# A change to a kernel

A Trainium2 kernel in Tile. Each change is traced through the code before it is run; then its result is given, and at the end why.

## The inputs

From the reference program:

~~~python
D_MODEL = 1024
BATCH = 1
SEQ = 1024
DEPTH = 2
N_REC_LAYERS = (DEPTH + 1) // 2
N_ATT_LAYERS = DEPTH // 2
D_A = D_MODEL // 2
A_HEADS = 4
A_BLOCK = D_A // A_HEADS
CONV_WIDTH = 4
CONV_PAD = (2, 1)
RGLRU_C = 8.0
D_B = D_MODEL // 2
B_HEADS = 4
B_DK = D_B // B_HEADS
B_DV = D_B // B_HEADS
CHUNK = 32
REC_IN = 2 * D_A + 5 * D_B
REC_SPLITS = (D_A, 2 * D_A, 2 * D_A + D_B, 2 * D_A + 2 * D_B, 2 * D_A + 3 * D_B, 2 * D_A + 4 * D_B)
HEAD_DIM = 64
N_Q_HEADS = D_MODEL // HEAD_DIM
N_KV_HEADS = 4
GROUP = N_Q_HEADS // N_KV_HEADS
WINDOW = 128
QBLOCK = 128
ROPE_THETA = 10000.0
QKV_OUT = (N_Q_HEADS + 2 * N_KV_HEADS) * HEAD_DIM
D_FF = 4 * D_MODEL
EPS = 1e-6
kernel_name = "hybrid_rglru_hgrn2_swa_encoder"
_first_inputs = setup_inputs
_narrow_inputs = setup_inputs
~~~

The reference program's inputs, by name, type and shape:

~~~text
x: float32 [1, 1024, 1024]
norm_g: float32 [2, 4, 1024]
rec_w_in: float32 [1, 1024, 3584]
rec_conv_w: float32 [1, 4, 512]
rec_conv_b: float32 [1, 512]
rg_w_r: float32 [1, 2, 4, 128, 128]
rg_b_r: float32 [1, 2, 512]
rg_w_i: float32 [1, 2, 4, 128, 128]
rg_b_i: float32 [1, 2, 512]
rg_lambda: float32 [1, 2, 512]
hgrn_lb_logits: float32 [2, 1, 512]
hgrn_norm_g: float32 [1, 512]
rec_w_out: float32 [1, 1024, 1024]
att_w_qkv: float32 [1, 1024, 1536]
att_sinks: float32 [1, 16]
att_w_o: float32 [1, 1024, 1024]
mlp_w1: float32 [2, 1024, 4096]
mlp_w2: float32 [2, 4096, 1024]
~~~

## The kernel

This version passes the check below. Parts that the changes do not touch are left out, as marked.

~~~python
from contextlib import ExitStack, contextmanager
import concourse.bass as bass
import concourse.tile as tile
from concourse import mybir
from concourse.masks import make_identity
from concourse._compat import with_exitstack
F32 = mybir.dt.float32
F32R = mybir.dt.float32r
BF16 = mybir.dt.bfloat16
U32 = mybir.dt.uint32
AF = mybir.ActivationFunctionType
ALU = mybir.AluOpType
AX = mybir.AxisListType
PSUM = bass.MemoryType.PSUM
DRAM = bass.MemoryType.DRAM
P = 128
D = 1024
S = 1024
KT = D // P
NB = S // P
DFF = 4 * D
EPS = 1e-6
DA = D // 2
DB = D // 2
HEADS = 4
HD = 64
NQ = 16
NKV = 4
GRP = NQ // NKV
TINY = 2.0 ** -60
ATT_ORDER = ("K00 Q010 Q000 K01 Q011 Q001 V00 !U00 !U01 !U02 V01 !U03 Q100 !U06 Q110 !U04 "
# ... lines 32 to 34 left out
REC_ORDER = ("X0 X1 L0 X2 A3 L1 X3 G0 L2 L3 V0 Q1 Q0 Z1 "
             "Z0 S0 z0 s0 z1 !O0 V1 S1 s1 Z3 Q2 G1 !O1 V2 "
             "Z2 G2 S2 z2 s2 !O2 z3 V3 Q3 S3 G3 s3 O3")
TABLES = {
# ... lines 39 to 42 left out
    AF.Ln: "natural_log_exp_and_others",
    AF.Sqrt: "sqrt_and_others",
}
@with_exitstack
def trunk_kernel(ctx, tc, x, norm_g, rec_w_in, rec_conv_w, rec_conv_b, rg_w_r, rg_b_r, rg_w_i,
# ... lines 48 to 50 left out
    V, A, G, T, Y = nc.vector, nc.scalar, nc.gpsimd, nc.tensor, nc.sync
    cst = ctx.enter_context(tc.tile_pool(name="cst", bufs=1))
    xp = ctx.enter_context(tc.tile_pool(name="xp", bufs=8))
    yp = ctx.enter_context(tc.tile_pool(name="yp", bufs=8))
    wp = ctx.enter_context(tc.tile_pool(name="wp", bufs=2))
    dr = ctx.enter_context(tc.tile_pool(name="dr", bufs=1, space=DRAM))
    ident = cst.tile([P, P], F32, name="ident")
    make_identity(nc, ident)
    psum = ctx.enter_context(tc.tile_pool(name="psum", bufs=1, space=PSUM))
    mm_state = {"n": 0, "att": False}
    def mm_ps(tag="mm"):
        if tag == "mm":
            mm_state["n"] += 1
            tag = "m0" if mm_state["att"] else f"m{mm_state['n'] % 2}"
        elif tag == "s":
            tag = "m1"
        return psum.tile([P, 512], F32, tag=tag, name=tag, bufs=4 if tag == "aux" else 2)
    @contextmanager
    def phase(name, **kw):
        with tc.tile_pool(name=name, bufs=1, **kw) as pool:
            mm_state["att"] = name == "att"
            yield pool
    def split(hi, lo, src, eng=None):
        A.activation(hi, src, AF.Copy)
        (eng or V).tensor_tensor(lo, src, hi, op=ALU.subtract)
    def load_split(dram_view, shape, pool, tag, bufs):
        raw = wp.tile(shape, F32, tag="raw", name="raw")
        Y.dma_start(raw, dram_view)
        both = pool.tile(shape[:1] + [2] + shape[1:], F32R, tag=tag, name=tag + "hl", bufs=bufs)
        hi, lo = both[:, 0], both[:, 1]
        split(hi, lo, raw, G if mm_state.get('pool_lo') else None)
        return hi, lo
    ahead = {}
    def load_w1(w, c0):
        if (id(w.tensor), c0, w.offset) in ahead:
            return ahead.pop((id(w.tensor), c0, w.offset))
        return load_split(w[:, c0:c0 + P].rearrange("(k p) c -> p k c", p=P), [P, KT, P], wp, "w1", 3)
    def prefetch(jobs):
        for w, c0 in jobs:
            ahead[id(w.tensor), c0, w.offset] = load_w1(w, c0)
    def proj(xt, w, half, fine=False):
        xh, xl = xt
        wh, wl = w
        o = mm_ps()
        nw = 256 if fine else 512
        for c0 in range(0, 512, nw):
# ... lines 97 to 102 left out
        return o
    def run_slabs(xt, jobs, fine=False):
        for hf in range(2):
            for w, evac in jobs:
                evac(hf, proj(xt, w, hf, fine))
    def rsqrt_mean(pool, ss, n, cnt, tag, act):
        def small(t):
            return pool.tile([P, n], F32, tag=tag + t, name=t, bufs=3)
        ms, y, e, r = (small(t) for t in "myer")
        V.tensor_scalar(ms, ss, 1.0 / cnt, EPS, op0=ALU.mult, op1=ALU.add)
        act(y, ms, AF.Ln)
        act(y, y, AF.Exp, scale=-0.5)
        V.tensor_tensor(e, y, y, op=ALU.mult)
        V.tensor_tensor(e, e, ms, op=ALU.mult)
        V.tensor_scalar(e, e, -0.5, 1.5, op0=ALU.mult, op1=ALU.add)
        V.tensor_tensor(r, y, e, op=ALU.mult)
        return r
    def rsqrt_neg2(pool, src, tag, junk=None):
        def small(t):
            return pool.tile([P, 1], F32, tag=tag + t, name=t, bufs=3)
        if junk is None:
            junk = pool.tile([P, D], BF16, tag="junk", name="junk", bufs=1)
        ss, ms, sq, y, e, r = (small(t) for t in "amsyer")
        A.activation(junk, src, AF.Square, accum_out=ss)
        V.tensor_scalar(ms, ss, 1.0 / D, EPS, op0=ALU.mult, op1=ALU.add)
        mm_state["sqrt"] = A.activation(sq, ms, AF.Sqrt)
        V.reciprocal(y, sq)
        V.scalar_tensor_tensor(e, y, ms[:, 0:1], y, op0=ALU.mult, op1=ALU.mult)
        V.scalar_tensor_tensor(r, e, -3.0, y, op0=ALU.add, op1=ALU.mult)
        return r
    def x_tile(name, dt=F32R):
        return xp.tile([P, 4, 512], dt, tag="x", name=name)
    class Acts:
        def __init__(self, strassen):
            self.strassen = strassen
            self.h, self.l, self.f = ([[None, None], [None, None]] for _ in range(3))
        def __iter__(self):
            return iter((self.h, self.l))
        def blocks(self, sh):
            for i in range(2):
                if not (self.strassen and sh):
                    self.h[i][sh], self.l[i][sh] = x_tile(f"xh{i}{sh}"), x_tile(f"xl{i}{sh}")
                if self.strassen:
                    self.f[i][sh] = x_tile(f"xf{i}{sh}", F32)
    def load_g(pool, layer, j):
        g = pool.tile([P, D], F32, tag="g", name="g", bufs=2)
        Y.dma_start(g, norm_g[layer, j, :].partition_broadcast(P))
        V.tensor_scalar(g, g, -0.5, None, op0=ALU.mult)
        return g
    def normed(pool, hb, g, hg):
        r = rsqrt_neg2(pool, hb, "rp", hg)
        V.scalar_tensor_tensor(hg, hb, r[:, 0:1], g, op0=ALU.mult, op1=ALU.mult)
    def turned(hg, i):
        pt = mm_ps("aux")
        for k in range(4):
            T.transpose(pt[:, k * P:(k + 1) * P], hg[:, (4 * i + k) * P:(4 * i + k + 1) * P], ident)
        return pt.rearrange("p (k c) -> p k c", k=4)
    def block_cols(b):
        return slice((b % 4) * P, (b % 4) * P + P)
    def prep(hg, xt, b):
        sh, blk = b // 4, block_cols(b)
        if b % 4 == 0:
            xt.blocks(sh)
        for i in range(2):
            p4 = turned(hg, i)
            hi, lo = xt.h[i][sh][:, :, blk], xt.l[i][sh][:, :, blk]
            A.activation(hi, p4, AF.Copy)
            V.tensor_tensor(lo, p4, hi, op=ALU.subtract)
            if xt.strassen:
                A.activation(xt.f[i][sh][:, :, blk], p4, AF.Copy)
    def g2_block(b, hids, ws, evac):
        n3 = 3 * len(hids)
        for c in range(2):
            o = mm_ps()
            n = 0
            for (hh, hl), (wh, wl) in zip(hids, ws):
                for p_, q_ in ((hh, wh), (hh, wl), (hl, wh)):
                    T.matmul(o, p_[:, b * P:(b + 1) * P], q_[:, c * 512:(c + 1) * 512],
                             start=(n == 0), stop=(n == n3 - 1))
                    n += 1
            ins = evac(slice(c * 512, (c + 1) * 512), o)
        return ins
    def make_tail(pool, acc, h_src, h_dst, layer, j_post, nxt, nbuf, mb):
        g_post = load_g(pool, layer, j_post)
        state = {}
        if nxt is not None:
            state["g"] = load_g(pool, *nxt)
            state["xt"] = Acts(nxt[1] == 2)
        def add_norm(b, after):
            m = acc[b]
            hb = pool.tile([P, D], F32, tag="hb", name="hb", bufs=nbuf)
            Y.dma_start(hb, h_src[b * P:(b + 1) * P, :])
            mg = pool.tile([P, D], F32, tag="mg", name="mg", bufs=mb)
            G.tensor_tensor(mg, m, g_post, op=ALU.mult)
            r = rsqrt_neg2(pool, m, "rt")
            ins = V.scalar_tensor_tensor(hb, mg, r[:, 0:1], hb, op0=ALU.mult, op1=ALU.add)
            if after is not None and nxt is None:
                tc.add_manual_dep(ins.ins, after.ins.name,
                                  mybir.DependencyInfo(mybir.DependencyClass.NoSync, mybir.DependencyReason.DATA),
                                  reason="evacuate the next block first")
            Y.dma_start(h_dst[b * P:(b + 1) * P, :], hb)
            if nxt is not None:
                normed(pool, hb, state["g"], m)
        def turn(b):
            if nxt is not None:
                prep(acc[b], state["xt"], b)
        return add_norm, turn, state
    def out_proj(ys, w, h_src, h_dst, layer, nxt, pre):
        hid = {}
        def two(k):
            t = xp.tile([P, 2, S], F32R, tag="x", name=f"hx{k}")
            hid[k] = (t[:, 0, :], t[:, 1, :])
            split(*hid[k], ys[k])
        def load_wo(k, pool, tag, bufs):
            return load_split(w[k * P:(k + 1) * P, :], [P, D], pool, tag, bufs)
        def copy(sl, o):
            return A.activation(acc[b][:, sl], o, AF.Copy)
        def add(sl, o):
            return V.tensor_tensor(acc[b][:, sl], o, acc[b][:, sl], op=ALU.add)
        for k in range(4):
            two(k)
        acc = {b: yp.tile([P, D], F32, tag="y", name=f"acc{b}") for b in range(4, NB)}
        ws = [load_wo(k, wp, "w1", 3) for k in range(3)] + [load_wo(3, xp, "x", 8)]
        for b in range(4, NB):
            g2_block(b, [hid[k] for k in range(4)], ws, copy)
        with phase("op") as pool:
            for k in (4, 5):
                two(k)
            for k in (6, 7):
                hid[k] = tuple(pool.tile([P, S], F32R, tag="hid", name=f"hid{v}", bufs=4) for v in "hl")
                split(*hid[k], ys[k])
            ws += [load_wo(k, pool, "wo", 4) for k in range(4, KT)]
            acc.update({b: yp.tile([P, D], F32, tag="y", name=f"acc{b}") for b in range(4)})
            add_norm, turn, st = make_tail(pool, acc, h_src, h_dst, layer, 1, nxt, 3, 2)
            for b in range(NB):
                if b < 4:
                    ins = g2_block(b, [hid[k] for k in range(KT)], ws, copy)
                else:
                    ins = g2_block(b, [hid[k] for k in range(4, KT)], ws[4:], add)
                if b >= 1:
                    add_norm(b - 1, ins)
                if b == 3:
                    prefetch(pre)
                if b == 4:
                    turn(0)
                if 4 <= b < 7:
                    turn(b - 3)
            add_norm(NB - 1, None)
        return st["xt"], acc
    n_pair = DFF // (2 * P)
    chunk_pairs = [range(1, 5), range(5, 8), range(8, 11), range(11, 14)]
    first_pair, last_pairs = 0, (14, 15)
    hid_d = {2 * p + e: dr.tile([P, S], F32, name=f"hid{2 * p + e}") for p in (first_pair, *last_pairs) for e in range(2)}
    hs_d = [{i: dr.tile([len(ps), P, 512], F32, name=f"hs{c}_{i}") for i in range(1, 8)}
            for c, ps in enumerate(chunk_pairs)]
    place = {p: (c, p - ps[0]) for c, ps in enumerate(chunk_pairs) for p in ps}
    def mlp(xt, hgs, layer, h_src, h_dst, nxt, pre):
        w1, w2 = mlp_w1[layer], mlp_w2[layer]
        f32 = lambda t: t.bitcast(F32)
        def strassen_in(pool):
            raws, ops, sums = {}, {}, {}
            def load(p):
                if p < 2:
                    t = pool.tile([P, KT, 2 * P], F32, tag="x" + "hl"[p] + "_7", name="raw2")
                else:
                    t = xp.tile([P, KT, 2 * P], F32, tag="x", name="raw2")
                Y.dma_start(t, w1[:, 2 * p * P:2 * (p + 1) * P].rearrange("(k p) c -> p k c", p=P))
                raws[p] = [t[:, :, 0:P], t[:, :, P:2 * P]]
            def put(p, i, hl):
                ops[p, i] = hl
            def pre_a(p):
                wh, wl = load_w1(w1, 2 * p * P)
                put(p, 1, (wh[:, 0:4], wl[:, 0:4]))
                put(p, 2, (wh[:, 4:8], wl[:, 4:8]))
            def quarters(p):
                r1, r2 = raws[p]
                return r1[:, 0:4], r1[:, 4:8], r2[:, 0:4], r2[:, 4:8]
            def sums1(p):
                a11, a12, a21, a22 = quarters(p)
                t = wp.tile([P, 2, 4, P], F32, tag="raw", name="s12")
                sums[p, 5], sums[p, 6] = t[:, 0], t[:, 1]
                V.tensor_tensor(t[:, 0], a21, a22, op=ALU.add)
                V.tensor_tensor(t[:, 1], t[:, 0], a11, op=ALU.subtract)
            def sums2(p):
                a11, a12, a21, a22 = quarters(p)
                t = wp.tile([P, 4, P], F32, tag="raw", name="s4")
                sums[p, 3] = t
                V.tensor_tensor(t, a12, sums[p, 6], op=ALU.subtract)
                V.tensor_tensor(a21, a11, a21, op=ALU.subtract)
            def lead_sums(p):
                a11, a12, a21, a22 = quarters(p)
                t = wp.tile([P, 4, P], F32, tag="raw", name="s1")
                sums[p, 5], sums[p, 6], sums[p, 3] = t, a11, a12
                V.tensor_tensor(t, a21, a22, op=ALU.add)
                V.tensor_tensor(a21, a11, a21, op=ALU.subtract)
                V.tensor_tensor(a11, t, a11, op=ALU.subtract)
                V.tensor_tensor(a12, a12, a11, op=ALU.subtract)
            def half(p, e, i, j):
                t = wp.tile([P, 2, KT, P], F32R, tag="w1", name="w1hl", bufs=3)
                h, l = t[:, 0], t[:, 1]
                split(h, l, raws[p][e])
                put(p, i, (h[:, 0:4], l[:, 0:4]))
                put(p, j, (h[:, 4:8], l[:, 4:8]))
            def sum_op(p, i):
                t = pool.tile([P, 2, 4, P], F32R, tag="ws", name="ws", bufs=3)
                split(t[:, 0], t[:, 1], sums.pop((p, i)))
                put(p, i, (t[:, 0], t[:, 1]))
# ... lines 310 to 326 left out
            def act_tiles(i):
                acts[i] = tuple(pool.tile([P, 4, 512], F32R, tag=f"x{v}_{i}", name=f"x{v}_{i}") for v in "hl")
            b11, b21 = xt.f[0][0], xt.f[1][0]
            def turn_far(b):
                blk = block_cols(b)
                h3, l3 = (t[:, :, blk] for t in acts[3])
                p4 = turned(hgs[b], 0)
                V.tensor_tensor(t1[:, :, blk], p4, b11[:, :, blk], op=ALU.subtract)
                p4 = turned(hgs[b], 1)
                A.activation(h3, p4, AF.Copy)
                V.tensor_tensor(l3, p4, h3, op=ALU.subtract)
                V.tensor_tensor(t2[:, :, blk], p4, t1[:, :, blk], op=ALU.subtract)
            def product(o, p, i, first, last):
                (ah, al), (bh, bl) = ops.pop((p, i)), acts[i]
                n = 0
                for k in range(4):
                    for a, b in ((ah, bh), (ah, bl), (al, bh)):
                        T.matmul(o, a[:, k, :], b[:, k, :], start=(first and n == 0), stop=(n == 11),
                                 skip_group_check=not first)
                        n += 1
            banks, temps, outs = {}, {}, {}
            half_s = (slice(0, 512), slice(512, 1024))
            def relu2(p, h, s, src):
                c = outs[p][h][:, half_s[s]]
                A.activation(c, c if src is None else src, AF.Relu)
                A.activation(c, c, AF.Square)
            def p1(p):
                banks[p, "a"] = mm_ps("aux")
                product(banks[p, "a"], p, 1, True, False)
                t = temps[p] = yp.tile([P, S], F32, tag="y", name="u")
                A.activation(t[:, half_s[0]], banks[p, "a"], AF.Copy)
            def p2(p):
                product(banks[p, "a"], p, 2, False, True)
                outs[p] = [yp.tile([P, S], F32, tag="y", name="hid0")]
                relu2(p, 0, 0, banks.pop((p, "a")))
            def store(p):
                t = temps[p]
                u2, u3 = t[:, half_s[0]], t[:, half_s[1]]
                c = lambda h, s: outs[p][h][:, half_s[s]]
                if p not in place:
                    for h in (1, 0):
                        Y.dma_start(hid_d[2 * p + h], outs[p][h])
# ... lines 369 to 371 left out
                s1, s2, s4 = u2, u3, yp.tile([P, 512], F32, tag="y", name="s4")
# ... lines 373 to 378 left out
            def side_by_side(p, i):
                t = temps[p]
                u2, u3 = t[:, half_s[0]], t[:, half_s[1]]
                c = lambda h, s: outs[p][h][:, half_s[s]]
                o = banks[p] if i == 4 else mm_ps({3: "m1", 5: "m0", 6: "aux", 7: "m1"}[i])
                banks[p] = o
                product(o, p, i, i != 4, True)
                if i == 3:
                    A.activation(c(0, 1), o, AF.Copy)
                elif i == 5:
                    outs[p].append(yp.tile([P, S], F32, tag="y", name="hid1"))
# ... lines 390 to 403 left out
            def rest(p, slot):
# ... lines 405 to 407 left out
                if slot == 1:
                    banks[p, "b"] = mm_ps("aux")
                    product(banks[p, "b"], p, 6, True, True)
                    V.tensor_tensor(u2, banks.pop((p, "b")), u2, op=ALU.add)
                elif slot == 3:
                    banks[p, "c"] = mm_ps("m0")
                    product(banks[p, "c"], p, 7, True, False)
                    V.tensor_tensor(u3, banks[p, "c"], u2, op=ALU.add)
                elif slot == 4:
                    banks[p, "d"] = mm_ps("m1")
                    product(banks[p, "d"], p, 5, True, False)
                    outs[p].append(yp.tile([P, S], F32, tag="y", name="hid1"))
                    V.tensor_tensor(c(1, 1), banks[p, "d"], u3, op=ALU.add)
                elif slot == 5:
                    product(banks[p, "c"], p, 4, False, True)
                    V.tensor_tensor(c(1, 0), banks.pop((p, "c")), u2, op=ALU.add)
                    relu2(p, 1, 1, None)
                elif slot == 6:
                    product(banks[p, "d"], p, 3, False, True)
                    V.tensor_tensor(c(0, 1), banks.pop((p, "d")), u2, op=ALU.add)
                    relu2(p, 1, 0, None)
# ... lines 429 to 495 left out
        acc = []
        def plain(js, tiles, first, tail, fill):
            add_norm, turn = tail or (None, None)
            hs, ws = [tiles[j][0] for j in js], [tiles[j][1] for j in js]
            def evac(sl, o):
                dst = acc[b][:, sl]
                if first:
                    return A.activation(dst, o, AF.Copy)
                return V.tensor_tensor(dst, o, dst, op=ALU.add)
# ... lines 505 to 515 left out
        def split_in_place(h, l):
            A.activation(h, f32(l), AF.Copy)
            V.tensor_tensor(l, f32(l), h, op=ALU.subtract)
        def plain_hid(j, t):
            h, l = t[:, 0], t[:, 1]
            Y.dma_start(f32(l), hid_d[j])
            return h, l
        def plain_w2(j, t):
            raw = wp.tile([P, D], F32, tag="raw", name="raw")
            Y.dma_start(raw, w2[j * P:(j + 1) * P, :])
            split(t[:, 0], t[:, 1], raw)
            return t[:, 0], t[:, 1]
        def hl_tile(pool, tag, **kw):
            return pool.tile([P, 2, S], F32R, tag=tag, name=tag + "hl", **kw)
        ORDER = (1, 6, 2, 7, 5, 4, 3)
        def strassen_out(pool):
            qt = pool.tile([P, 4, 512], F32, tag="f", name="q", bufs=6)
            seq = [(c, i) for c in range(len(chunk_pairs)) for i in ORDER]
            src, ops = {}, {}
            def tile_n(where, tag, dt, name, n, **kw):
                return where.tile([P, 4, 512], dt, tag=tag, name=name, **kw)[:, 0:n]
            def fetch(k):
                c, i = seq[k]
                ps = chunk_pairs[c]
                n = len(ps)
                l = tile_n(xp, "x", F32R, "hidl", n)
                Y.dma_start(f32(l), hs_d[c][i].rearrange("n p c -> p n c"))
                ops[k] = [l]
                if i == 1:
                    rows = w2[2 * ps[0] * P:2 * (ps[-1] + 1) * P, :].rearrange("(n e p) d -> e p n d", e=2, p=P)
                    for name, e, d in (("11", 0, 0), ("12", 0, 1), ("22", 1, 1), ("21", 1, 0)):
                        t = src[c, name] = tile_n(pool, "f", F32, "b" + name, n, bufs=6)
                        Y.dma_start(t, rows[e][:, :, d * 512:(d + 1) * 512])
            def prep(k):
                c, i = seq[k]
                n = len(chunk_pairs[c])
                b = lambda name: src[c, name]
                if i == 6:
                    t2 = src[c, "t2"] = tile_n(pool, "f", F32, "t2", n, bufs=6)
                    V.tensor_tensor(b("12"), b("12"), b("11"), op=ALU.subtract)
                    V.tensor_tensor(t2, b("22"), b("12"), op=ALU.subtract)
                l = ops[k][0]
                h = tile_n(xp, "x", F32R, "hidh", n)
                split_in_place(h, l)
                wh = tile_n(wp, "w1", F32R, "w2h", n, bufs=3)
                wl = tile_n(xp, "x", F32R, "w2l", n)
                split(wh, wl, b({1: "11", 6: "t2", 2: "21", 7: "11", 5: "12", 4: "21", 3: "22"}[i]))
                ops[k] = (h, l, wh, wl)
                if i == 6:
                    V.tensor_tensor(b("11"), b("t2"), b("11"), op=ALU.subtract)
                if i == 2:
                    V.tensor_tensor(b("21"), b("21"), b("t2"), op=ALU.subtract)
# ... lines 568 to 590 left out
            def finish():
                for m in range(4):
                    q = qt[:, m, :]
                    V.tensor_tensor(acc[m][:, 512:1024], acc[m][:, 512:1024], q, op=ALU.add)
                for m in range(4):
                    t = acc[4 + m].rearrange("p (e c) -> p e c", e=2)
                    q = qt[:, m:m + 1, :].to_broadcast([P, 2, 512])
                    V.tensor_tensor(t, t, q, op=ALU.add)
# ... lines 599 to 601 left out
        with phase("mlp2", reuse_waits="tile") as pool:
# ... lines 603 to 610 left out
            acc += [yp.tile([P, D], F32, tag="y", name=f"acc{b}") for b in range(NB)]
# ... lines 612 to 616 left out
            def last_ops(j):
                hids[j] = plain_hid(j, hl_tile(pool, "f", bufs=6))
                split_in_place(*hids[j])
                i = js.index(j)
                tiles[j] = hids[j], plain_w2(j, hl_tile(wp, "w1", bufs=3) if i < 2 else hl_tile(pool, "f", bufs=6))
# ... lines 622 to 636 left out
    def rec_mix(xt, r):
        w_in = rec_w_in[r]
        ys = [yp.tile([P, S], F32, tag="y", name=f"y{i}") for i in range(KT)]
        with phase("rec") as pool:
            def small(name, n):
                return pool.tile([P, n], F32, name=name)
            def h512(name, bufs=1):
                return pool.tile([P, 512], F32, tag=name, name=name, bufs=bufs)
            def t4(name, bufs=1, shape=(P, S)):
                return pool.tile(list(shape), F32, tag=name, name=name, bufs=bufs)
# ... lines 647 to 700 left out
            for d in range(2):
                m = pool.tile([P, P], F32, name=f"msk{d}")
# ... lines 703 to 708 left out
            for d in range(2):
                for hf in range(2):
                    a_ = pool.tile([P, 4, P], F32, name=f"att{d}{hf}")
# ... lines 712 to 715 left out
            def link(ins):
                if chain:
                    tc.add_manual_dep(ins.ins, chain[-1].ins.name,
                                      mybir.DependencyInfo(mybir.DependencyClass.NoSync, mybir.DependencyReason.DATA),
                                      reason="activation table order")
                chain.append(ins)
            def tab(out_, in_, func, **kw):
                if TABLES[func] != now[0]:
                    now[0] = TABLES[func]
                    link(A.preload_act_table_set(now[0]))
                link(A.activation(out_, in_, func, **kw))
            halves = [slice(0, 512), slice(512, 1024)]
            def rg_lru(hb, xa):
                wg = pool.tile([P, 2, 2, P], F32, tag="wg", name="wg", bufs=1)
# ... lines 730 to 737 left out
                xh, xl = (pool.tile([P, S], F32R, tag=f"st{v}", name=f"xc{v}", bufs=1) for v in range(2))
                V.tensor_copy(xh, xc)
                V.tensor_tensor(xl, xc, xh, op=ALU.subtract)
                gh, gl = (pool.tile([P, 2, 2, P], F32R, tag=t, name=t, bufs=1) for t in ("kd", "kt"))
# ... lines 742 to 745 left out
                for d, hf in order:
                    c = 4 * d + hb
                    pr, pi = mm_ps("aux"), mm_ps("aux")
                    for i, o in enumerate((pr, pi)):
                        for n, (a_, b_) in enumerate(((gh, xh), (gh, xl), (gl, xh))):
                            T.matmul(o, a_[:, i, d, :], b_[:, halves[hf]], start=(n == 0), stop=(n == 2))
                    rts[d, hf], its[d, hf], ths[d, hf] = h512("sp", 4), h512("km", 4), h512("g2", 4)
                    tab(rts[d, hf], pr, AF.Sigmoid, bias=br[:, c:c + 1])
                    tab(its[d, hf], pi, AF.Sigmoid, bias=bi[:, c:c + 1])
                    tab(ths[d, hf], rts[d, hf], AF.Tanh, scale=ncl[:, c:c + 1])
                    G.tensor_tensor(its[d, hf], its[d, hf], xc[:, halves[hf]], op=ALU.mult)
                for d, hf in order:
                    c = 4 * d + hb
                    e2 = h512("e3")
                    tab(rts[d, hf], rts[d, hf], AF.Exp, scale=cl[:, c:c + 1])
                    V.tensor_tensor(e2, rts[d, hf], rts[d, hf], op=ALU.mult)
                    V.scalar_tensor_tensor(ths[d, hf], e2, 1.0, ths[d, hf], op0=ALU.add, op1=ALU.mult)
                hs = [t4("qs0"), t4("qs1")]
                for i, (d, hf) in enumerate(order):
                    th, at, it, h, sl = ths[d, hf], rts[d, hf], its[d, hf], hs[d], halves[hf]
                    tab(th, th, AF.Sqrt)
                    V.tensor_tensor(it, it, th, op=ALU.mult)
                    if d == 0:
                        init = 0.0 if i % 2 == 0 else h[:, 511:512]
                        V.tensor_tensor_scan(h[:, sl], at, it, initial=init, op0=ALU.mult, op1=ALU.add)
                    else:
                        init = 0.0 if i % 2 == 0 else h[:, 512:513]
                        V.tensor_tensor_scan(h[:, sl][:, ::-1], at[:, ::-1], it[:, ::-1], initial=init,
                                             op0=ALU.mult, op1=ALU.add)
                G.tensor_tensor(hs[0], hs[0], hs[1], op=ALU.add)
                V.tensor_tensor(ys[hb], ys[hb], hs[0], op=ALU.mult)
            def hg_f(c, zps):
                sp, km = h512("sp", 4), h512("km", 4)
                tab(sp, zps, AF.Sigmoid)
                V.tensor_scalar(sp, sp, omlb[:, c:c + 1], lb[:, c:c + 1], op0=ALU.mult, op1=ALU.add)
                V.tensor_scalar(km, sp, -1.0, 1.0, op0=ALU.mult, op1=ALU.add)
                g2 = h512("g2", 4)
                V.tensor_scalar(g2, sp, 1.0 / TINY, 1.0, op0=ALU.mult, op1=ALU.min)
                V.tensor_scalar(sp, sp, TINY, None, op0=ALU.max)
                return sp, km, g2
            def hg_cum(d, sp, g2):
                tab(sp, sp, AF.Ln)
                tab(g2, g2, AF.Ln)
                for s in range(8):
                    u = slice(s * 64, s * 64 + 64)
                    a_, b_ = sp[:, u], g2[:, u]
                    if d:
                        a_, b_ = a_[:, ::-1], b_[:, ::-1]
                    V.tensor_tensor_scan(a_, a_, b_, initial=0.0, op0=ALU.add, op1=ALU.add)
            def hg_dir(d, hf, cc, km, g2, q, v_n, qs, s_all):
                f, l = (0, 1) if d == 0 else (1, 0)
                sl = halves[hf]
                last, mid = (63, 31) if d == 0 else (0, 32)
                c3 = cc.rearrange("p (s t) -> p s t", t=64)
                tb = c3[:, :, last:last + 1].to_broadcast([P, 8, 64])
                mb = c3[:, :, mid:mid + 1].to_broadcast([P, 8, 64])
                e1, d1, e3, e4 = cc, g2, h512("e3"), h512("e4")
                V.tensor_tensor(d1.rearrange("p (s t) -> p s t", t=64), tb, c3, op=ALU.subtract)
                V.tensor_tensor(e3.rearrange("p (s t) -> p s t", t=64), c3, mb, op=ALU.subtract)
                tab(e1, cc, AF.Exp)
                tab(d1, d1, AF.Exp)
                tab(e4, e3, AF.Exp, scale=-1.0)
                tab(e3, e3, AF.Exp)
                v4 = lambda t_: t_.rearrange("p (n s t) -> p n s t", s=2, t=64)
                e14, d14, q4, km4 = v4(e1), v4(d1), v4(q[:, sl]), v4(km)
                lk = pool.tile([P, 2, 4, 64], F32, tag="lk", name="lk", bufs=1)
                q64l, k64f = lk[:, 0], lk[:, 1]
                kd = h512("kd")
                qs4, kd4 = v4(qs[:, sl]), v4(kd)
                et = lambda sub: e14[:, :, sub, last:last + 1].to_broadcast([P, 4, 64])
                V.tensor_tensor(qs4[:, :, f, :], q4[:, :, f, :], e14[:, :, f, :], op=ALU.mult)
# ... lines 817 to 820 left out
                V.tensor_tensor(kd4[:, :, f, :], k64f, et(l), op=ALU.mult)
                V.tensor_tensor(e3, e3, q[:, sl], op=ALU.mult)
                V.tensor_tensor(e4, e4, km, op=ALU.mult)
                dec = pool.tile([P, 4], F32, tag="dec", name="dec", bufs=4)
                V.tensor_tensor(dec, e14[:, :, 0, last], e14[:, :, 1, last], op=ALU.mult)
                pa = mm_ps("aux")
                for n in range(4):
                    o = n * P
                    ff = slice(o + 64 * f, o + 64 * f + 64)
                    ll = slice(o + 64 * l, o + 64 * l + 64)
                    fp, lp = slice(64 * f, 64 * f + 64), slice(64 * l, 64 * l + 64)
                    T.matmul(pa[:, ff], e4[:, o:o + P], e3[:, ff], start=True, stop=True)
                    T.matmul(pa[lp, ll], e4[:, ll], e3[:, ll], start=True, stop=True)
                    T.matmul(pa[fp, ll], k64f[:, n, :], q64l[:, n, :], start=True, stop=True)
                at = att_t[d, hf]
                V.copy_predicated(at, msk[d].rearrange("p (o c) -> p o c", o=1).to_broadcast([P, 4, P]),
                                  pa.rearrange("p (n c) -> p n c", n=4))
                pk = mm_ps("aux")
                for n in range(4):
                    T.transpose(pk[:, n * P:(n + 1) * P], kd[:, n * P:(n + 1) * P], ident)
                kt = h512("kt")
                A.activation(kt, pk, AF.Copy)
                pu = mm_ps("aux")
                order = range(4) if d == 0 else range(3, -1, -1)
                for n in order:
                    T.matmul(pu[:, n * P:(n + 1) * P], kt[:, n * P:(n + 1) * P], v_n[:, 4 * hf + n, :],
                             start=True, stop=True)
                for n in order:
                    nb = 4 * hf + n
                    nx = nb + 1 if d == 0 else nb - 1
                    if not 0 <= nx < NB:
                        continue
                    if nb == (0 if d == 0 else NB - 1):
# ... lines 854 to 860 left out
            def do_q(hd):
                q = qs_[hd] = t4("q", 2)
                def evac(hf, o):
                    A.activation(q[:, halves[hf]], o, AF.Copy)
                run_slabs(xt, [(load_w1(w_in, col(0, hd)), evac)])
            def do_v(hd):
                v_n = vs_[hd] = t4("v_n", 1, (P, NB, P))
                def evac(hf, o):
                    vt = h512("vt", 2)
                    A.activation(vt, o, AF.Copy)
                    pv = mm_ps("aux")
                    for n in range(4):
                        T.transpose(pv[:, n * P:(n + 1) * P], vt[:, n * P:(n + 1) * P], ident)
                    A.activation(v_n[:, 4 * hf:4 * hf + 4, :], pv.rearrange("p (n c) -> p n c", n=4), AF.Copy)
                run_slabs(xt, [(load_w1(w_in, col(3, hd)), evac)])
            def stage1(hd, d):
                w = load_w1(w_in, col(1 + d, hd))
                hfs = (0, 1) if d == 0 else (1, 0)
                for hf in hfs:
                    fs[hd, d, hf] = hg_f(4 * d + hd, proj(xt, w, hf))
                for hf in hfs:
                    hg_cum(d, fs[hd, d, hf][0], fs[hd, d, hf][2])
            def stage2(hd, d):
                dirs[hd, d] = t4(f"qs{d}"), t4(f"st{d}", 1, (P, NB, P))
                for hf in ((0, 1) if d == 0 else (1, 0)):
                    hg_dir(d, hf, *fs.pop((hd, d, hf)), qs_[hd], vs_[hd], *dirs[hd, d])
            def o_final(hd):
                y, v_n = ys[HEADS + hd], vs_[hd]
                for hf in range(2):
                    po = mm_ps("aux")
                    both = h512("vt", 2)
                    V.tensor_tensor(both.rearrange("p (n c) -> p n c", n=4), att_t[0, hf], att_t[1, hf], op=ALU.add)
                    for n in range(4):
# ... lines 894 to 896 left out
                        for d in range(2):
                            qs, st = dirs[hd, d]
                            if nb != (0 if d == 0 else NB - 1):
                                terms.append((qs[:, nb * P:(nb + 1) * P], st[:, nb, :]))
                        for i, (a_, b_) in enumerate(terms):
                            T.matmul(o, a_, b_, start=(i == 0), stop=(i == len(terms) - 1))
                    sq = h512("kt")
                    A.activation(sq, po, AF.Square)
                    ss = pool.tile([P, 4], F32, tag="oss", name="oss", bufs=2)
                    V.tensor_reduce(ss, sq.rearrange("p (n c) -> p n c", n=4), op=ALU.add, axis=AX.X)
                    rr = rsqrt_mean(pool, ss, 4, P, "ro", tab)
                    V.tensor_tensor(sq.rearrange("p (n c) -> p n c", n=4), po.rearrange("p (n c) -> p n c", n=4),
                                    rr.rearrange("p (n o) -> p n o", o=1).to_broadcast([P, 4, P]), op=ALU.mult)
                    pt = mm_ps("aux")
                    for n in range(4):
                        T.transpose(pt[:, n * P:(n + 1) * P], sq[:, n * P:(n + 1) * P], ident)
                    yh = y[:, halves[hf]]
                    V.scalar_tensor_tensor(yh, pt, ng[:, hd:hd + 1], yh, op0=ALU.mult, op1=ALU.mult)
            def gate_a(i):
                def evac(hf, o):
                    tab(ys[i][:, halves[hf]], o, AF.Gelu_apprx_tanh)
                return load_w1(w_in, DA + i * P), evac
            def gate_b(hd):
                def evac(hf, o):
                    yh = ys[HEADS + hd][:, halves[hf]]
                    tab(yh, o, AF.Sigmoid)
                    V.tensor_tensor(yh, o, yh, op=ALU.mult)
                run_slabs(xt, [(load_w1(w_in, col(4, hd)), evac)])
            def do_xa(hb):
                xa = t4("q", 2)
                def evac(hf, o):
                    A.activation(xa[:, halves[hf]], o, AF.Copy)
                run_slabs(xt, [(load_w1(w_in, hb * P), evac)])
                return xa
            run_slabs(xt, [gate_a(i) for i in range(3)], True)
            xas = {}
            steps = {
# ... lines 934 to 952 left out
    def attention(xt, a):
        w_qkv = att_w_qkv[a]
        ys = [yp.tile([P, S], F32, tag="y", name=f"y{i}") for i in range(KT)]
        with phase("att") as pool:
            cos, sin = pool.tile([P, S], F32, name="cos"), pool.tile([P, S], F32, name="sin")
            Y.dma_start(cos, cos_t)
            Y.dma_start(sin, sin_t)
            mask = pool.tile([P, 384], BF16, name="mask")
# ... lines 961 to 965 left out
            sink, nsink = pool.tile([P, NQ], F32, name="sink"), pool.tile([P, NQ], F32, name="nsink")
            Y.dma_start(sink, att_sinks[a].partition_broadcast(P))
            V.tensor_scalar(nsink, sink, -1.0, None, op0=ALU.mult)
            def h512(name, bufs=2):
                return pool.tile([P, 512], F32, tag=name, name=name, bufs=bufs)
            def slab(c0, put):
                def evac(hf, o):
                    sl = slice(hf * 512, hf * 512 + 512)
                    qf, rot = h512("qf"), h512("rot", 2)
                    A.activation(qf, o, AF.Copy)
                    for i, j in ((0, 1), (1, 0), (2, 3), (3, 2)):
                        Y.dma_start(rot[32 * i:32 * i + 32, :], qf[32 * j:32 * j + 32, :])
                    V.tensor_tensor(qf, qf, cos[:, sl], op=ALU.mult)
                    G.tensor_tensor(rot, rot, sin[:, sl], op=ALU.mult)
                    (G if mm_state.get('pool_lo') else V).tensor_tensor(qf, qf, rot, op=ALU.add)
                    put(hf, sl, qf)
                return load_w1(w_qkv, c0), evac
            lo64, hi64 = slice(0, 64), slice(64, 128)
            kh, kl, vs = {}, {}, {}
            def put_k(pair):
                def f(hf, sl, r):
                    for e in range(2):
                        g = 2 * pair + e
                        src, oth = (lo64, hi64) if e == 0 else (hi64, lo64)
                        A.activation(kh[g][src, sl], r[src, :], AF.Copy)
                        V.tensor_tensor(kl[g][src, sl], r[src, :], kh[g][src, sl], op=ALU.subtract)
                        Y.dma_start(kl[g][oth, sl].bitcast(F32), kl[g][src, sl].bitcast(F32))
                        Y.dma_start(kh[g][oth, sl].bitcast(F32), kh[g][src, sl].bitcast(F32))
                return f
            def t4r(name, bufs):
                return pool.tile([P, S], F32R, tag=name, name=name, bufs=bufs)
            def put_q(g, e0):
                def f(hf, sl, r):
                    for e in range(2):
                        src, oth = (lo64, hi64) if e == 0 else (hi64, lo64)
                        t = qst[g, hf, e0 + e]
                        A.activation(t[src, :], r[src, :], AF.Copy)
                        (G if g else V).tensor_tensor(t[oth, :], r[src, :], t[src, :], op=ALU.subtract)
                return f
            def do_v(pair):
                for e in range(2):
                    vs[2 * pair + e] = pool.tile([P, NB, P], F32R, tag="vs", name="vs", bufs=2)
                def evac(hf, o):
                    vt = h512("qf")
                    A.activation(vt, o, AF.Copy)
                    pv = mm_ps("aux")
                    for n in range(4):
                        T.transpose(pv[:, n * P:(n + 1) * P], vt[:, n * P:(n + 1) * P], ident)
                    pv4 = pv.rearrange("p (n e c) -> p n e c", n=4, e=2)
                    for e in range(2):
                        t = vs[2 * pair + e][:, 4 * hf:4 * hf + 4, :]
                        A.activation(t[:, :, 0:64], pv4[:, :, e, :], AF.Copy)
                        V.tensor_tensor(t[:, :, 64:128], pv4[:, :, e, :], t[:, :, 0:64], op=ALU.subtract)
                return load_w1(w_qkv, (NQ + NKV) * HD + pair * P), evac
            qst = {}
            def new_qst(g, hf):
                for j in range(GRP):
                    qst[g, hf, j] = pool.tile([P, 512], F32R, tag="qst", name="qst", bufs=8)
            def new_kv(pair):
                for e in range(2):
                    kh[2 * pair + e] = t4r("kh", 2)
                    kl[2 * pair + e] = t4r("kl", 2)
            def k_job(pair):
                return slab(NQ * HD + pair * P, put_k(pair))
            def unit(g, n):
                lo, hi = max(n - 1, 0), min(n + 2, NB)
                nk = hi - lo
                mo = (lo - n + 1) * P
                qo = (n % 4) * P
                nm = pool.tile([P, GRP], F32, tag="nm", name="nm", bufs=2)
                sm = pool.tile([P, GRP, 3 * P + 1], F32, tag="sm", name="sm", bufs=2)
                heads = slice(g * GRP, (g + 1) * GRP)
                G.tensor_copy(sm[:, :, 0:1], nsink[:, heads].rearrange("p (j o) -> p j o", o=1))
                for j in range(GRP):
                    if j % 2 == 0:
                        pair = [mm_ps("s")[:, 0:nk * P] for _ in range(2)]
                        q2 = [qst[g, n // 4, j + e][:, qo:qo + P] for e in range(2)]
                        kv = slice(lo * P, hi * P)
                        for e in range(2):
                            T.matmul(pair[e], q2[e], kh[g][:, kv], start=True, stop=False)
                        for e, rows in enumerate((lo64, hi64)):
                            T.matmul(pair[e], q2[e][rows, :], kl[g][rows, kv], start=False, stop=True)
                    o = pair[j % 2]
                    V.tensor_tensor_reduce(out=sm[:, j, 1:1 + nk * P], in0=o, in1=mask[:, mo:mo + nk * P], scale=-0.125,
                                           scalar=nsink[:, g * GRP + j:g * GRP + j + 1], op0=ALU.add, op1=ALU.min,
                                           accum_out=nm[:, j:j + 1])
                den = pool.tile([P, GRP], F32, tag="den", name="den", bufs=2)
                for j in range(GRP):
                    e_ = sm[:, j, 0:1 + nk * P]
                    A.activation(e_, e_, AF.Exp, scale=-1.0, bias=nm[:, j:j + 1], accum_out=den[:, j:j + 1])
                V.reciprocal(den, den)
                po = mm_ps("aux")
                for kc in range(nk):
                    pt = mm_ps("aux")
                    for j in range(GRP):
                        T.transpose(pt[:, j * P:(j + 1) * P], sm[:, j, 1 + kc * P:1 + (kc + 1) * P], ident)
                    ph = pool.tile([P, 512], F32R, tag="ph", name="ph", bufs=2)
                    pl = pool.tile([P, 512], F32R, tag="pl", name="pl", bufs=2)
                    split(ph, pl, pt)
                    a_ = vs[g][:, lo + kc, :]
                    T.matmul(po, a_, ph, start=(kc == 0), stop=False)
                    T.matmul(po, a_, pl, start=False, stop=(kc == nk - 1))
                rd = mm_ps("aux")
                for j in range(GRP):
                    T.transpose(rd[0:64, j * P:(j + 1) * P], den[:, j:j + 1].to_broadcast([P, 64]), ident)
                ph_ = pool.tile([64, 512], F32, tag="po", name="posb", bufs=1)
                A.activation(ph_, po[64:128, :], AF.Copy)
                V.tensor_tensor(ph_, po[0:64, :], ph_, op=ALU.add)
                for j in range(GRP):
                    dst = ys[2 * g + j // 2][64 * (j % 2):64 * (j % 2) + 64, n * P:(n + 1) * P]
                    V.tensor_tensor(dst, rd[0:64, j * P:(j + 1) * P], ph_[:, j * P:(j + 1) * P], op=ALU.mult)
            jobs, seen = {}, 0
            def start_job(key):
                kind, i = key[0], int(key[1])
                if kind == "K":
                    new_kv(i)
                    return k_job(i)
                if kind == "V":
                    return do_v(i)
                s2 = int(key[2])
                return slab(i * GRP * HD + s2 * P, put_q(i, 2 * s2))
            for st in ATT_ORDER.split():
                if "U" in st:
                    g, n = int(st[-2]), int(st[-1])
                    mm_state["pool_lo"] = True
                    if st[0] == "!":
                        with tc.high_priority():
                            unit(g, n)
# ... lines 1094 to 1096 left out
                key, hf = st[:-1], int(st[-1])
                if key not in jobs:
                    jobs[key] = start_job(key)
                if key[0] == "Q" and (int(key[1]), hf, 0) not in qst:
                    new_qst(int(key[1]), hf)
                w, evac = jobs[key]
                seen += 1
                evac(hf, proj(xt, w, hf, seen <= 6))
            mm_state["pool_lo"] = False
        return ys
    depth = norm_g.shape[0]
    n_sub = 2 * depth
    hd_ = [x[0]] + [dr.tile([S, D], F32, name=f"hres{i}") for i in range(n_sub - 1)] + [out[0]]
    def first_slabs(layer):
        if layer >= depth:
            return []
        if layer % 2 == 0:
            return [(rec_w_in[layer // 2], DA + i * P) for i in range(3)]
        return [(att_w_qkv[layer // 2], c) for c in (NQ * HD, 0, P)]
    with phase("pre") as pool:
        A.preload_act_table(AF.Sqrt)
        xt = Acts(False)
        hbs = []
        def load_x(b):
            hbs.append(pool.tile([P, D], F32, tag="hb", name="hb", bufs=NB))
            Y.dma_start(hbs[b], x[0, b * P:(b + 1) * P, :])
# ... lines 1123 to 1126 left out
        for b in range(NB):
            hg = pool.tile([P, D], F32, tag="hg", name="hg", bufs=4)
            normed(pool, hbs[b], g0, hg)
            prep(hg, xt, b)
            prefetch(todo[b:b + 1])
            if b + 2 < NB:
                load_x(b + 2)
    for layer in range(depth):
# ... lines 1135 to 1141 left out
        xt, hgs = out_proj(ys, w_o, hd_[2 * layer], hd_[2 * layer + 1], layer, (layer, 2),
                           [(mlp_w1[layer], 2 * j * P) for j in range(3)])
        nxt = (layer + 1, 0) if layer + 1 < depth else None
        xt = mlp(xt, hgs, layer, hd_[2 * layer + 1], hd_[2 * layer + 2], nxt, first_slabs(layer + 1))
_INS = ['x', 'norm_g', 'rec_w_in', 'rec_conv_w', 'rec_conv_b', 'rg_w_r', 'rg_b_r', 'rg_w_i', 'rg_b_i',
        'rg_lambda', 'hgrn_lb_logits', 'hgrn_norm_g', 'rec_w_out', 'att_w_qkv', 'att_sinks', 'att_w_o',
        'mlp_w1', 'mlp_w2']
_OUTS = [((1, 1024, 1024), 'float32')]
def _rope_tables(np):
    half = HD // 2
    pos = np.arange(S, dtype=np.float32)
    inv = np.float32(10000.0) ** (-np.arange(0, HD, 2, dtype=np.float32) / np.float32(HD))
    ang = pos[None, :] * inv.astype(np.float32)[:, None]
    c, s = np.cos(ang).astype(np.float32), np.sin(ang).astype(np.float32)
    cos = np.concatenate([c, c, c, c], axis=0)
    sin = np.concatenate([-s, s, -s, s], axis=0)
    return np.ascontiguousarray(cos), np.ascontiguousarray(sin)
def kernel(**inputs):
    import numpy as _np
    import concourse.bacc as _bacc
    import concourse.tile as _tile
    from concourse import mybir as _mybir
    from concourse.bass_utils import run_bass_kernel_spmd as _run
    nc = _bacc.Bacc("TRN2", target_bir_lowering=False, num_devices=1)
    arrays, args = {}, []
    cos, sin = _rope_tables(_np)
    feeds = [(n, _np.ascontiguousarray(inputs[n])) for n in _INS] + [("cos", cos), ("sin", sin)]
    for name, a in feeds:
        arrays[f"in_{name}_dram"] = a
        args.append(nc.dram_tensor(f"in_{name}_dram", a.shape, _mybir.dt.from_np(a.dtype), kind="ExternalInput").ap())
    for i, (shape, dtype) in enumerate(_OUTS):
        dt = _mybir.dt.from_np(_np.dtype(dtype))
        args.append(nc.dram_tensor(f"out_{i}_dram", shape, dt, kind="ExternalOutput").ap())
# ... lines 1175 to 1179 left out
~~~

## The check

Each version is built for the chip and then run in the instruction-level simulator with its race detector on. The run must end, and the outputs must be finite and agree with the reference within bounds. A version can fail by a data race, a semaphore race, a deadlock, NaN or inf, wrong values, a read of memory that it has not written, or a refusal by the build. The simulator fills memory that was never written with NaN and refuses most reads of bytes that still belong to an earlier tile. Tile gives a tile its slot at its first write; tiles of one tag take their slots in the order in which the code first writes them, while other ready work may be reordered; a deadlock over slots is found when the kernel is built.

## Change 1, to the kernel above

~~~diff
--- before.py
+++ after.py
@@ -188,21 +188,43 @@
         if nxt is not None:
             state["g"] = load_g(pool, *nxt)
             state["xt"] = Acts(nxt[1] == 2)
+        def add_norm_last(b, after):
+            m = acc[b]
+            hb = pool.tile([P, D], F32, tag="hb", name="hb", bufs=nbuf)
+            Y.dma_start(hb, h_src[b * P:(b + 1) * P, :])
+            mg = pool.tile([P, D], F32, tag="mg", name="mg", bufs=mb)
+            ss, ms, sq, y, e, r = (pool.tile([P, n], F32, tag="rt" + t, name=t, bufs=3)
+                                   for t, n in zip("amsyer", (2, 1, 1, 1, 1, 1)))
+            junk = pool.tile([P, D], BF16, tag="junk", name="junk", bufs=1)
+            halves = (slice(0, 512), slice(512, 1024))
+            for i, sl in enumerate(halves):
+                A.activation(junk[:, sl], m[:, sl], AF.Square, accum_out=ss[:, i:i + 1])
+                V.tensor_tensor(mg[:, sl], m[:, sl], g_post[:, sl], op=ALU.mult)
+            V.tensor_tensor(ms, ss[:, 0:1], ss[:, 1:2], op=ALU.add)
+            V.tensor_scalar(ms, ms, 1.0 / D, EPS, op0=ALU.mult, op1=ALU.add)
+            A.activation(sq, ms, AF.Sqrt)
+            V.reciprocal(y, sq)
+            V.scalar_tensor_tensor(e, y, ms[:, 0:1], y, op0=ALU.mult, op1=ALU.mult)
+            V.scalar_tensor_tensor(r, e, -3.0, y, op0=ALU.add, op1=ALU.mult)
+            for sl in halves:
+                ins = V.scalar_tensor_tensor(hb[:, sl], mg[:, sl], r[:, 0:1], hb[:, sl], op0=ALU.mult, op1=ALU.add)
+                if after is not None:
+                    tc.add_manual_dep(ins.ins, after.ins.name,
+                                      mybir.DependencyInfo(mybir.DependencyClass.NoSync, mybir.DependencyReason.DATA),
+                                      reason="evacuate the next block first")
+                Y.dma_start(h_dst[b * P:(b + 1) * P, sl], hb[:, sl])
         def add_norm(b, after):
+            if nxt is None:
+                return add_norm_last(b, after)
             m = acc[b]
             hb = pool.tile([P, D], F32, tag="hb", name="hb", bufs=nbuf)
             Y.dma_start(hb, h_src[b * P:(b + 1) * P, :])
             mg = pool.tile([P, D], F32, tag="mg", name="mg", bufs=mb)
             G.tensor_tensor(mg, m, g_post, op=ALU.mult)
             r = rsqrt_neg2(pool, m, "rt")
-            ins = V.scalar_tensor_tensor(hb, mg, r[:, 0:1], hb, op0=ALU.mult, op1=ALU.add)
-            if after is not None and nxt is None:
-                tc.add_manual_dep(ins.ins, after.ins.name,
-                                  mybir.DependencyInfo(mybir.DependencyClass.NoSync, mybir.DependencyReason.DATA),
-                                  reason="evacuate the next block first")
+            V.scalar_tensor_tensor(hb, mg, r[:, 0:1], hb, op0=ALU.mult, op1=ALU.add)
             Y.dma_start(h_dst[b * P:(b + 1) * P, :], hb)
-            if nxt is not None:
-                normed(pool, hb, state["g"], m)
+            normed(pool, hb, state["g"], m)
         def turn(b):
             if nxt is not None:
                 prep(acc[b], state["xt"], b)
@@ -1037,15 +1059,10 @@
                 heads = slice(g * GRP, (g + 1) * GRP)
                 G.tensor_copy(sm[:, :, 0:1], nsink[:, heads].rearrange("p (j o) -> p j o", o=1))
                 for j in range(GRP):
-                    if j % 2 == 0:
-                        pair = [mm_ps("s")[:, 0:nk * P] for _ in range(2)]
-                        q2 = [qst[g, n // 4, j + e][:, qo:qo + P] for e in range(2)]
-                        kv = slice(lo * P, hi * P)
-                        for e in range(2):
-                            T.matmul(pair[e], q2[e], kh[g][:, kv], start=True, stop=False)
-                        for e, rows in enumerate((lo64, hi64)):
-                            T.matmul(pair[e], q2[e][rows, :], kl[g][rows, kv], start=False, stop=True)
-                    o = pair[j % 2]
+                    o = mm_ps("s")[:, 0:nk * P]
+                    q = qst[g, n // 4, j][:, qo:qo + P]
+                    T.matmul(o, q, kh[g][:, lo * P:hi * P], start=True, stop=False)
+                    T.matmul(o, q, kl[g][:, lo * P:hi * P], start=False, stop=True)
                     V.tensor_tensor_reduce(out=sm[:, j, 1:1 + nk * P], in0=o, in1=mask[:, mo:mo + nk * P], scale=-0.125,
                                            scalar=nsink[:, g * GRP + j:g * GRP + j + 1], op0=ALU.add, op1=ALU.min,
                                            accum_out=nm[:, j:j + 1])
~~~

### Trace

**Step 1. The hunks.**
- Hunk 1a adds `add_norm_last`. It touches tags `hb`, `mg`, `rta`, `rtm`, `rts`, `rty`, `rte`, `rtr`, `junk`, two half-row column slices, and the store to `h_dst`.
- Hunk 1b makes `add_norm` return through it when `nxt is None`. The other path keeps the Pool multiply, the whole-row update and `normed`.
- Hunk 2 replaces the paired score matmuls in `unit` with one full-height pair per head. It touches PSUM tag `m1` (2 banks) and the tiles `qst`, `kh`, `kl`.

**Step 2. Names and shapes in `add_norm_last`.** `zip("amsyer", (2, 1, 1, 1, 1, 1))` gives six pairs, unpacked to `ss, ms, sq, y, e, r`. So `ss` is [128,2] under `rta` and the rest are [128,1]. `pool`, `g_post`, `acc`, `nbuf` and `mb` come from the enclosing `make_tail`. `h_src` and `h_dst` are its arguments. `halves` is local. No name is unbound.

Space: `rta` grows from 4 to 8 bytes per partition, times 3 buffers. `hb`, `mg` and `junk` keep their shapes and buffer counts. The growth is at most a padding unit.

**Step 3. Is every byte written before it is read?** Trip i=0: ScalarE writes `junk[:, 0:512]` and accumulates into `ss[:, 0:1]`; VectorE writes `mg[:, 0:512]`. Trip i=1 does columns 512:1024 and `ss[:, 1:2]`.

Then `V.tensor_tensor(ms, ss[:, 0:1], ss[:, 1:2], op=ALU.add)` reads both columns, each written by its own accumulate. Could an accumulate start from NaN in unwritten `ss`? The same form, `accum_out=den[:, j:j + 1]` into an unzeroed tile, runs in `unit`, and the Trainium skill describes the accumulator as an engine register summed along the free dim and given as an output. The column is replaced. `junk` is never read.

**Step 4. Arithmetic.** `ms = (ss0+ss1)/1024 + EPS`, `sq = sqrt(ms)`, `y = 1/sq`, `e = y*ms*y`, close to 1, and `r = (e-3)*y`, close to `-2/sqrt(ms)`. `load_g` scales g by -0.5, so `mg*r` equals `m*g/sqrt(ms)`. This is the chain of `rsqrt_neg2`; only the order of summation differs.

Table sets: Square and Sqrt are the functions that the old path used here too, so no new function enters.

**Step 5. Engine and operand rules.** The multiply moves from Pool to VectorE: `m[:, sl]` and `g_post[:, sl]` are both SBUF fp32 and start at partition 0, so the two-input quadrant hazard does not arise. `ss[:, 0:1]` and `ss[:, 1:2]` likewise share quadrant 0. The Trainium skill warns that VectorE program order alone does not make a fresh [P,1] scalar safe for the next instruction. Here all of these are Pool tiles tracked by Tile, including `r[:, 0:1]` as a scalar, and Tile emits the semaphores for read-after-write.

**Step 6. Does a half store race with the other half's update?** The load of `hb` covers [128,1024], and both updates wait for it. Update 0 writes columns 0:512, then the DMA reads columns 0:512 into `h_dst[b*P:(b+1)*P, 0:512]`. Update 1 writes columns 512:1024 in place. The byte ranges are disjoint in SBUF and DRAM. The next tile of tag `hb` in that slot must wait for both stores, since both access the tile. Trips b=0 and b=7 cover rows 0:128 and 896:1024, and together the halves fill all of `out[0]`.

**Step 7. Can the manual dependency close a cycle?** `after` is an instruction that already exists when `add_norm` is called; `ins` is created later. Two NoSync edges now lead from `after` to the two updates, both forward in program order. `mg` now has its first write on VectorE, where it may wait for the slot of an earlier block's `mg`. That slot is released by the earlier block's two updates, whose own `after` precedes this block's norm. Every wait points backward. The lines of `plain` that pass `after` are left out, but its printed `evac` returns the evacuating instruction, and for the last block `None` skips both edges.

**Step 8. What went away?** The new path no longer sets `mm_state["sqrt"]`. No printed line reads it. `rsqrt_neg2` has already set it from the pre phase and every `out_proj`, so the key exists and names a real earlier instruction; any reader is in left-out lines. On the `nxt` path the removed dependency applied only when `nxt is None`, so nothing is lost there.

**Step 9. Scores: what do the operands hold?** For e=0, `put_q` writes high parts to rows 0:64 and low parts to rows 64:128 of `qst`; for e=1 the halves swap. `put_k` writes `kh` and `kl` on `src` rows and copies both to `oth` rows by DMA, so each half of each tile holds the same 64 rows.

First matmul: `qh·kh + ql·kh`, as before. The second was restricted to the high rows, giving `qh·kl`; now K=128 gives `qh·kl + ql·kl`. Does that double a term? The rows of `q` are high and low, not two copies, so each product appears once. The added `ql·kl` is the true smallest term, which makes the score closer to exact.

**Step 10. Are all those rows written?** `kl[g][oth, sl]` is written by `Y.dma_start(kl[g][oth, sl].bitcast(F32), ...)`. The earlier code already read both halves of `kl` across e=0 and e=1, and the first matmul already reads all 128 rows of `qst`.

Columns: n=0 gives lo=0, hi=2, N=256; n=3 gives columns 256:640; n=7 gives lo=6, hi=8, columns 768:1024. These ranges are unchanged, and N never exceeds 384, inside one bank's 512.

**Step 11. PSUM.** j=0 takes one `m1` bank, j=1 the other, j=2 waits for the reduce that reads j=0, and j=3 waits for j=1's. With `att` set, ordinary projections use `m0`, so nothing else claims `m1` here. Each bank has one group open: `start=True, stop=False`, then `start=False, stop=True`, with the same output slice, so the first clears the bits and the second adds. The previous row-tiled pair is gone, which removes simultaneous row tiles altogether. `pair`, `q2` and `kv` have no later use in `unit`.

**Step 12. Forecast.** No fault was found. The riskiest new access is the full-height read of `kl[g]`, since half of its rows arrive by DMA; the `put_k` line that copies `kl[g][src, sl]` to `kl[g][oth, sl]` closes it, with Tile ordering the read after it. The split store in `add_norm_last` is closed by disjoint columns. The residual doubt lies in the left-out lines of `plain` and the phase around it. The version is expected to pass.

Verdict before the run: it passes the check (chance of passing: 92 in 100).

### Result

The version passed the check.

## Why change 1 passed

A near version failed with a data race:

~~~text
PsumBankConflict: PSUM bank conflict (core 0): PE WRITE(m1_10133) and the earlier PE WRITE(m1_10133) both use PSUM bank 4, partitions 0-31, and nothing orders them: the earlier instruction is PE instruction #5612 and engine PE is only synchronized with PE instructions through #5596. PSUM collision: two Tensor Engine matmuls from different row tiles (stationary operands at SBUF partitions 0 and 64, tiling mode 64x128) write the same PSUM bank quadrant (partitions 0-127 and 0-127) without ordering. The PE array runs different row tiles of one tiling mode concurrently; on trn2 this is NRT error 1004 (PSUM_COLLISION) at 4 or more fp32 columns per matmul and silently wrong sums at 1-2 columns.
[cut]
~~~

From that version to this one (the hunks that bear on the fault; 2 others are left out):

~~~diff
--- before.py
+++ after.py
@@ -1038,13 +1060,8 @@
                 G.tensor_copy(sm[:, :, 0:1], nsink[:, heads].rearrange("p (j o) -> p j o", o=1))
                 for j in range(GRP):
-                    if j % 2 == 0:
-                        pair = [mm_ps("s")[:, 0:nk * P] for _ in range(2)]
-                        q2 = [qst[g, n // 4, j + e][:, qo:qo + P] for e in range(2)]
-                        kv = slice(lo * P, hi * P)
-                        for i, (k_, swap) in enumerate(((kh, 0), (kh, 1), (kl, 0))):
-                            for e in range(2):
-                                rows = (lo64, hi64)[e ^ swap]
-                                T.matmul(pair[e], q2[e][rows, :], k_[g][rows, kv], start=(i == 0), stop=(i == 2))
-                    o = pair[j % 2]
+                    o = mm_ps("s")[:, 0:nk * P]
+                    q = qst[g, n // 4, j][:, qo:qo + P]
+                    T.matmul(o, q, kh[g][:, lo * P:hi * P], start=True, stop=False)
+                    T.matmul(o, q, kl[g][:, lo * P:hi * P], start=False, stop=True)
                     V.tensor_tensor_reduce(out=sm[:, j, 1:1 + nk * P], in0=o, in1=mask[:, mo:mo + nk * P], scale=-0.125,
                                            scalar=nsink[:, g * GRP + j:g * GRP + j + 1], op0=ALU.add, op1=ALU.min,
~~~

The score matmuls in `unit` are the place most easily broken. Now `T.matmul(o, q, kh[g][:, lo * P:hi * P], start=True, stop=False)` and its `kl` partner both take all 128 rows of `q`. One full-height tile therefore writes each `m1` bank, and queue order is enough for the accumulation.

The near version took `rows = (lo64, hi64)[e ^ swap]` for `(kh, 0), (kh, 1), (kl, 0)`. For e=0 that is rows 0:64, then 64:128, then 0:64, all into `pair[0]`; e=1 mirrors it in `pair[1]`. The message reports just this: stationary operands at partitions 0 and 64, mode 64x128, both in bank 4, unordered. It names no source line; the likely pair is two successive matmuls of one `pair[e]`.

The deciding rule is in the message and the PSUM page alike: different row tiles of one tiling mode may not write one bank quadrant unordered.

The kernel before the change also had half-row matmuls, but each score tile got one full-height matmul and then a single half-row one, and the next tile in its bank waits for the reduce that reads it, so no bank met two row tiles of one tiling mode unordered.

The values hold because `put_q` keeps high and low parts in opposite halves while `put_k` copies `kh` and `kl` to both; the wider second matmul only adds low times low. The chip was not run.

The trace in hindsight. Step 11 decided it: one open group per `m1` bank, and "removes simultaneous row tiles altogether" within `unit`. That is the near version's fault, though the trace treated it in one sentence. Steps 9 and 10 closed the values and the written rows; recounting gives columns 256:640 for n=3 and at most 384 columns, as stated. Step 7 leaned on the left-out lines of `plain`: that the last block passes `None` is printed only in `out_proj`, where `nxt` is not `None`. Step 8 left a reader of `mm_state["sqrt"]` to unseen lines. The pass settles both doubts for this build and simulation only.

To carry over. When attention matmuls are cut to half the contraction rows, list for each PSUM bank quadrant the start partitions of the stationary operands written into it: two different row tiles of one tiling mode in one bank quadrant need ordering beyond the TensorE queue, while full-height matmuls do not.
